# A change to a kernel

A Trainium2 kernel in Tile. Each change is traced through the code before it is run; then its result is given, and at the end why.

## The inputs

From the reference program:

~~~python
D_MODEL = 1024
BATCH = 1
SEQ = 512
DEPTH = 2
CHUNK = 64
EPS = 1e-6
NEG_INF = -1e30
N_BRANCH = 3
BR_WIDTH = 512
SGU_BLOCK = 128
SGU_GROUPS = 8
SGU_GROUP_DIM = BR_WIDTH // SGU_GROUPS
MLA_HEADS = 8
MLA_NOPE = 64
MLA_ROPE = 32
MLA_V = 64
MLA_QK = MLA_NOPE + MLA_ROPE
MLA_Q_RANK = 256
MLA_KV_RANK = 128
ROPE_BASE = 10000.0
Q_BLOCK = 128
CA_HEADS = 8
CA_HEAD_DIM = BR_WIDTH // CA_HEADS
LEFT_CHUNKS = 8
BAND = (LEFT_CHUNKS + 1) * CHUNK
REL_CLIP = 128
IN_WIDTHS = (BR_WIDTH, BR_WIDTH, BR_WIDTH,
             MLA_Q_RANK, MLA_KV_RANK, MLA_ROPE, BR_WIDTH,
             BR_WIDTH, BR_WIDTH, BR_WIDTH, BR_WIDTH,
             N_BRANCH * D_MODEL)
D_IN = sum(IN_WIDTHS)
kernel_name = "hybrid_sgu_mla_chunkattn_streaming"
_drawn_inputs = setup_inputs
def setup_inputs(seed: int = 0) -> dict:
    key = jax.random.key(seed)
    ks = jax.random.split(key, 16)
    f32 = jnp.float32
    L, D = DEPTH, D_MODEL
    nrm = lambda k, shape, s: jax.random.normal(k, shape, f32) * s
    return {
        "x": jax.random.normal(ks[0], (BATCH, SEQ, D), f32),
        "w_in": nrm(ks[1], (L, D, D_IN), D ** -0.5),
        "pre_g": 1.0 + nrm(ks[2], (L, D), 0.1),
        "post_g": 1.0 + nrm(ks[3], (L, D), 0.1),
        "sgu_ln_g": 1.0 + nrm(ks[4], (L, BR_WIDTH), 0.1),
        "sgu_ln_b": nrm(ks[5], (L, BR_WIDTH), 0.02),
        "sgu_w": nrm(ks[6], (L, SGU_GROUPS, SGU_BLOCK, SGU_BLOCK), SGU_BLOCK ** -0.5),
        "sgu_b": 1.0 + nrm(ks[7], (L, SGU_GROUPS, SGU_BLOCK), 0.1),
        "mla_q_norm_g": 1.0 + nrm(ks[8], (L, MLA_Q_RANK), 0.1),
        "mla_kv_norm_g": 1.0 + nrm(ks[9], (L, MLA_KV_RANK), 0.1),
        "mla_w_uq": nrm(ks[10], (L, MLA_Q_RANK, MLA_HEADS * MLA_QK), MLA_Q_RANK ** -0.5),
        "mla_w_ukv": nrm(ks[11], (L, MLA_KV_RANK, MLA_HEADS * (MLA_NOPE + MLA_V)), MLA_KV_RANK ** -0.5),
        "ca_rel_bias": nrm(ks[12], (L, CA_HEADS, 2 * REL_CLIP + 1), 0.5),
        "w_branch": nrm(ks[13], (L, N_BRANCH, BR_WIDTH, D), BR_WIDTH ** -0.5),
        "gate_b": nrm(ks[14], (L, N_BRANCH, D), 0.1),
        "w_out": nrm(ks[15], (L, D, D), D ** -0.5),
    }
def setup_inputs(seed=0):
    import zlib
    import numpy as np
    out = dict(_drawn_inputs(seed))
    spreads = {}
    factors = {'sgu_ln_b': 4.672, 'mla_q_norm_g': 4.733, 'mla_kv_norm_g': 2.946}
    for name, (base, spread) in spreads.items():
        noise = np.random.default_rng([zlib.crc32(name.encode()), seed]).standard_normal(out[name].shape)
        drawn = base * np.exp(spread * noise) if base else spread * noise
        out[name] = __import__('jax').numpy.asarray(drawn.astype(out[name].dtype))
    for name, factor in factors.items():
        out[name] = (out[name] * factor).astype(out[name].dtype)
    return out
~~~

## The kernel

This version passes the check below. Parts that the changes do not touch are left out, as marked.

~~~python
from contextlib import ExitStack
import concourse.bass as bass
import concourse.tile as tile
from concourse import bass_utils, mybir
from concourse.masks import make_identity
from concourse._compat import with_exitstack
F32 = mybir.dt.float32
F32R = mybir.dt.float32r
AF = mybir.ActivationFunctionType
ALU = mybir.AluOpType
AX = mybir.AxisListType
PSUM = bass.MemoryType.PSUM
P = 128
L = 2
D = 1024
S = 512
KT = D // P
TB = S // P
BW = 512
BT = BW // P
H = 8
QK = 96
NOPE = 64
ROPE = 32
HALF = ROPE // 2
# ... lines 26 to 58 stand in the diff
    x1 = dr.tile([S, D], F32, name="x1")
    ZB = 3 * PTS + 2 * P
    g_.memset(PT_h[:, ZB:ZB + P].bitcast(F32), 0.0)
    g_.memset(PT_l[:, ZB:ZB + P].bitcast(F32), 0.0)
    cnt = [0]
    def split_w(src_ap, cols, pool=True):
        raw = wp.tile([P, 1024], F32, name="wraw", tag="wraw", bufs=3)
        nc.sync.dma_start(out=raw[:, :cols], in_=src_ap)
        hi = wp.tile([P, 1024], F32R, name="whi", tag="whi", bufs=4)
        lo = wp.tile([P, 1024], F32R, name="wlo", tag="wlo", bufs=4)
        s_.copy(out=hi[:, :cols], in_=raw[:, :cols])
        e = v_
        if pool:
            cnt[0] += 1
            e = g_ if cnt[0] % 2 == 0 else v_
        e.tensor_tensor(out=lo[:, :cols], in0=raw[:, :cols], in1=f32(hi[:, :cols]), op=ALU.subtract)
        return hi, lo
    def mm3(ps, lh, ll, rh, rl, start, stop):
        t_.matmul(out=ps, lhsT=lh, rhs=rh, start=start, stop=False)
        t_.matmul(out=ps, lhsT=lh, rhs=rl, start=False, stop=False)
        t_.matmul(out=ps, lhsT=ll, rhs=rh, start=False, stop=stop)
    def main():
# ... lines 81 to 129 stand in the diff
        ps = main()
        tbs = slice(tb * P, (tb + 1) * P)
        for j, (hi, lo) in enumerate(pieces):
            for kk in range(2):
                kt = 2 * j + kk
                mm3(ps[:, :n], A_h[:, kt, tbs], A_l[:, kt, tbs],
                    hi[:, kk * n:(kk + 1) * n], lo[:, kk * n:(kk + 1) * n], kt == 0, kt == KT - 1)
        return ps
    def fm_unit(src, done):
        hi, lo = split_w(src, 1024)
        ps = main()
        for kt in range(KT):
            mm3(ps, hi[:, kt * P:(kt + 1) * P], lo[:, kt * P:(kt + 1) * P],
                A_h[:, kt, :], A_l[:, kt, :], kt == 0, kt == KT - 1)
            if kt == KT // 2 - 1:
                yield 2.56
        done(ps)
        yield 2.56
# ... lines 148 to 162 stand in the diff
            ths = []
            def tanh(ps):
                th = tmp_t()
                s_.activation(out=th, in_=ps, func=AF.Tanh, scale=0.5,
                              bias=c["gbh"][:, i * KT + m:i * KT + m + 1])
                ths.append(th)
            yield from fm_unit(wgate[l, i * KT + m], tanh)
            th = ths[0]
            if m % 2 == 0:
                brw = split_w(wbr[l, i, m // 2], 1024)
            pb = main()
            o = (m % 2) * BW
            for kt in range(BT):
                mm3(pb, brw[0][:, o + kt * P:o + (kt + 1) * P], brw[1][:, o + kt * P:o + (kt + 1) * P],
                    ys[kt][0], ys[kt][1], kt == 0, kt == BT - 1)
            if i == 0:
                v_.scalar_tensor_tensor(out=mrg[:, m, :], in0=th, scalar=1.0, in1=pb, op0=ALU.add, op1=ALU.mult)
            else:
                v_.scalar_tensor_tensor(out=th, in0=th, scalar=1.0, in1=pb, op0=ALU.add, op1=ALU.mult)
# ... lines 182 to 190 stand in the diff
        for tb in range(TB):
            ps = tm_unit(pv, BW, tb)
            st = sm.tile([P, 6], F32, name="bst", tag="bst")
            v_.bn_stats(out=st, in_=ps)
            mv = sm.tile([P, 2], F32, name="bmv", tag="bmv")
            v_.bn_aggr(out=mv, in_=st)
            ve = sm.tile([P, 1], F32, name="bve", tag="bve")
            g_.tensor_scalar(out=ve, in0=mv[:, 1:2], scalar1=EPS, scalar2=None, op0=ALU.add)
            r = sm.tile([P, 1], F32, name="br", tag="br")
            g_.tensor_tensor(out=r, in0=ve, in1=mhalf[:, 0:1], op=ALU.pow)
            vn = tmp_t()
# ... lines 202 to 215 stand in the diff
        nc.sync.dma_start(out=raw, in_=sgu_wt[l])
        g_.affine_select(out=raw.rearrange("p (g t) -> p g t", g=H), in_=raw.rearrange("p (g t) -> p g t", g=H),
                         pattern=[[0, H], [1, P]], compare_op=ALU.is_ge, fill=0.0, base=0, channel_multiplier=-1)
        wh = wp.tile([P, 1024], F32R, name="whi", tag="whi", bufs=4)
        wl = wp.tile([P, 1024], F32R, name="wlo", tag="wlo", bufs=4)
        s_.copy(out=wh, in_=raw)
# ... lines 222 to 247 stand in the diff
    def ca_qk(l, kind, p, qk):
        hi, lo = qtile("qh"), qtile("ql")
        qk[(kind, p)] = (hi, lo)
        def done(ps):
            if kind == 0:
                s_.activation(out=hi, in_=ps, func=AF.Copy, scale=0.125)
                v_.scalar_tensor_tensor(out=lo, in0=ps, scalar=0.125, in1=f32(hi), op0=ALU.mult, op1=ALU.subtract)
            else:
                split_ps(hi, lo, ps)
# ... lines 257 to 263 stand in the diff
        nn = max(n, 256)
        ps = pss.tile([P, S], F32, name="ps_s", tag="ps_s")
        qs = slice(qb * P, (qb + 1) * P)
        mm3(ps[:, :nn], qh[:, qs], ql[:, qs], kh[:, :nn], kl[:, :nn], True, True)
        return ps, n
    def norm_p(pp, n, se):
        rc = sm.tile([P, 1], F32, name="rc", tag="rc")
        v_.reciprocal(out=rc, in_=se)
        v_.tensor_scalar(out=pp[:, :n], in0=pp[:, :n], scalar1=rc, scalar2=None, op0=ALU.mult)
    def turn_p(pp, qb):
        n = (qb + 1) * P
        pt = tpsum()
        for kb in range(qb + 1):
            t_.transpose(pt[:, kb * P:(kb + 1) * P], pp[:, kb * P:(kb + 1) * P], ident)
        src = pt[:, :n].rearrange("p (k q) -> p k q", k=qb + 1)
        def dst(T):
            b = T[:, qb * P:(qb + 1) * P]
            return bass.AP(b.tensor, b.offset, [list(b.ap[0]), [PTS, qb + 1], [1, P]])
        s_.copy(out=dst(PT_h), in_=src)
        v_.tensor_tensor(out=dst(PT_l), in0=src, in1=f32(dst(PT_h)), op=ALU.subtract)
    def av(h):
        po = pso.tile([P, S], F32, name="po", tag="po")
        for kb in range(TB):
            q0 = min(kb, 2) * P
            n = S - q0
            o = kb * PTS + q0
            lv = vt[:, kb, h * P:(h + 1) * P]
            t_.matmul(out=po[:, q0:], lhsT=lv, rhs=PT_h[:, o:o + n], start=kb == 0, stop=False)
            t_.matmul(out=po[:, q0:], lhsT=lv, rhs=PT_l[:, o:o + n], start=False, stop=kb == TB - 1)
        return po
    def add_halves(po, yo, j):
# ... lines 295 to 302 stand in the diff
        return y
    def split_v(tb, hs, ps_v, nh):
        dv = vt[:, tb, hs * P:(hs + nh) * P].rearrange("p (h s c) -> p h s c", s=2, c=64)
        s_.copy(out=dv[:, :, 0, :], in_=ps_v)
        v_.tensor_tensor(out=dv[:, :, 1, :], in0=ps_v, in1=f32(dv[:, :, 0, :]), op=ALU.subtract)
    def ca_v(l):
        pc = [split_w(wtm[l, 3, j], 1024, False) for j in range(4)]
        for tb in range(TB):
            ps = tm_unit(pc, BW, tb)
# ... lines 312 to 318 stand in the diff
    def ca_p(h, qb, q, k, bias):
        b0 = (h % 2) * 64
        bs = slice(b0, b0 + 64)
        ps, n = scores(q[0][bs], q[1][bs], k[0][bs], k[1][bs], qb)
        pp = p_t(qb)
        mx = sm.tile([P, 1], F32, name="mx", tag="mx")
        v_.tensor_tensor_reduce(out=pp[:, :n], in0=ps[:, :n], in1=bias[:, S - n:S], scale=1.0, scalar=-3e38,
                                op0=ALU.add, op1=ALU.max, accum_out=mx)
        nm = sm.tile([P, 1], F32, name="nm", tag="nm")
        g_.tensor_scalar(out=nm, in0=mx, scalar1=-1.0, scalar2=None, op0=ALU.mult)
        se = sm.tile([P, 1], F32, name="se", tag="se")
        s_.activation(out=pp[:, :n], in_=pp[:, :n], func=AF.Exp, bias=nm, accum_out=se)
        norm_p(pp, n, se)
        return pp
    def mla_p(qb, q, k):
        sc = QK ** -0.5
        ps, n = scores(q[0][0:QK], q[1][0:QK], k[0][0:QK], k[1][0:QK], qb)
        v_.memset(ps[0:64, n - 64:n], NEG)
        nm = sm.tile([P, 1], F32, name="nm", tag="nm")
        v_.tensor_reduce(out=nm, in_=ps[:, :n], axis=AX.X, op=ALU.max, negate=True)
        ns = sm.tile([P, 1], F32, name="mx", tag="mx")
        g_.tensor_scalar(out=ns, in0=nm, scalar1=sc, scalar2=None, op0=ALU.mult)
        pp = p_t(qb)
        se = sm.tile([P, 1], F32, name="se", tag="se")
        s_.activation(out=pp[:, :n], in_=ps[:, :n], func=AF.Exp, bias=ns, scale=sc, accum_out=se)
        norm_p(pp, n, se)
        return pp
    def rope(e, x1_, x2_, cs, sn, view):
        ts = [tmp_t(), tmp_t()]
        tv = [view(ts[i // 2][:, (i % 2) * 256:(i % 2) * 256 + 256]) for i in range(4)]
        e.tensor_tensor(out=tv[0], in0=x1_, in1=cs, op=ALU.mult)
        e.tensor_tensor(out=tv[1], in0=x2_, in1=sn, op=ALU.mult)
        e.tensor_tensor(out=tv[2], in0=x1_, in1=sn, op=ALU.mult)
# ... lines 352 to 358 stand in the diff
        for tb in range(TB):
            ps = tm_unit(pc, 416, tb)
            ss = sm.tile([P, 4], F32, name="ss", tag="ss")
            j = tmp_t()
# ... lines 363 to 370 stand in the diff
            yield 4.2
        rope(g_, krp[:, :, 0:HALF], krp[:, :, HALF:ROPE], cos, sin,
             lambda t: t[:, 0:64].rearrange("p (a b) -> p a b", b=HALF))
    def mla_c(c, st):
        ct = []
        for k in range(3):
# ... lines 377 to 383 stand in the diff
            ct.append(y)
            yield 0.3
        st["ct"] = ct
    def mla_up(l, hh, st):
        ct, krp = st["ct"], st["krp"]
        qh, ql = split_w(wuq[l, hh], 768, False)
        kh, kl = split_w(wukv[l, hh], 512, False)
        st["v", hh] = (kh, kl)
        st["k"] = []
        for tb in range(TB):
            tbs = slice(tb * P, (tb + 1) * P)
            ps = main()
            for kt in range(2):
                mm3(ps[:, 0:384], ct[kt][0][:, tbs], ct[kt][1][:, tbs],
                    qh[:, kt * 384:(kt + 1) * 384], ql[:, kt * 384:(kt + 1) * 384], kt == 0, kt == 1)
# ... lines 399 to 405 stand in the diff
            st["k"].append(kt_)
            yield 1.3
        qv = YT[:, :, 0:384].rearrange("p t (h c) -> p t h c", c=QK)
        sh = [P, TB, 4, HALF]
        rope(v_, qv[:, :, :, NOPE:NOPE + HALF], qv[:, :, :, NOPE + HALF:QK],
             cos.unsqueeze(2).broadcast_to(sh), sin.unsqueeze(2).broadcast_to(sh),
             lambda t: t.rearrange("p (a h b) -> p a h b", h=4, b=HALF))
    def mla_v(l, hh, st):
        ct = st["ct"]
        kh, kl = st["v", hh]
        for tb in range(TB):
            tbs = slice(tb * P, (tb + 1) * P)
            ps = main()
            mm3(ps[:, 0:256], ct[2][0][:, tbs], ct[2][1][:, tbs], kh[:, 256:512], kl[:, 256:512], True, True)
            split_v(tb, hh * 4, ps[:, 0:256].rearrange("p (h c) -> p h c", c=64), 4)
            yield 0.4
    def mla_qk(st, hl, which):
        src = st["k"] if which else [YT[:, tb, :] for tb in range(TB)]
        pt = tpsum()
        for tb in range(TB):
            t_.transpose(pt[0:QK, tb * P:(tb + 1) * P], src[tb][:, hl * QK:(hl + 1) * QK], ident)
        hi, lo = qtile("qh"), qtile("ql")
        split_ps(hi[0:QK], lo[0:QK], pt[0:QK])
        return hi, lo
    def run(gen):
        r = None
        for r in gen:
            pass
# ... lines 434 to 609 stand in the diff
    x = np.asarray(i['x'])
    w = np.asarray(i['w_in'])
    def tm(a, n):
        K = a.shape[1]
        return a.reshape(L, K // 256, 2, P, n).transpose(0, 1, 3, 2, 4).reshape(L, K // 256, P, 2 * n)
    def fm(a):
        K, M = a.shape[1:]
        return a.reshape(L, K // P, P, M // P, P).transpose(0, 3, 2, 1, 4).reshape(L, M // P, P, K)
    r = {'x': x.reshape(S, D)}
    r['wtm'] = np.stack([tm(w[:, :, a:a + 512], 512) for a in (512, 0, 1024, 3488)], 1)
    r['wqd'] = tm(w[:, :, 1536:1952], 416)
    r['wfm'] = fm(np.concatenate([w[:, :, a:a + 512] for a in (2464, 2976, 4000, 1952)], 2))
    r['wgate'] = fm(w[:, :, 4512:])
    uq = np.asarray(i['mla_w_uq'])
    r['wuq'] = np.stack([tm(uq[:, :, h * 384:(h + 1) * 384], 384)[:, 0] for h in range(2)], 1)
    ukv = np.asarray(i['mla_w_ukv'])
    r['wukv'] = ukv.reshape(L, P, 2, 4, 2, 64).transpose(0, 2, 1, 4, 3, 5).reshape(L, 2, P, 512)
    wb = np.asarray(i['w_branch'])
    r['wbr'] = wb.reshape(L, 3, BT, P, 4, 2, P).transpose(0, 1, 4, 3, 5, 2, 6).reshape(L, 3, 4, P, 1024)
    wo = np.asarray(i['w_out'])
# ... lines 630 to 649 stand in the diff
    import concourse.bacc as _bacc
    import concourse.tile as _tile
    from concourse import mybir as _mybir
    from concourse.bass_utils import run_bass_kernel_spmd as _run
    lay = _layout(inputs)
    nc = _bacc.Bacc("TRN2", target_bir_lowering=False, num_devices=1)
    arrays, args = {}, []
    for name in _INS:
        a = _np.ascontiguousarray(lay[name])
        arrays[f"in_{name}_dram"] = a
        args.append(nc.dram_tensor(f"in_{name}_dram", a.shape, _mybir.dt.from_np(a.dtype), kind="ExternalInput").ap())
    for i, (shape, dtype) in enumerate(_OUTS):
        dt = _mybir.dt.from_np(_np.dtype(dtype))
        args.append(nc.dram_tensor(f"out_{i}_dram", shape, dt, kind="ExternalOutput").ap())
# ... lines 664 to 667 left out
~~~

## The check

Each version is built for the chip and then run in the instruction-level simulator with its race detector on. The run must end, and the outputs must be finite and agree with the reference within bounds. A version can fail by a data race, a semaphore race, a deadlock, NaN or inf, wrong values, a read of memory that it has not written, or a refusal by the build. The simulator fills memory that was never written with NaN and refuses most reads of bytes that still belong to an earlier tile. Tile gives a tile its slot at its first write; tiles of one tag take their slots in the order in which the code first writes them, while other ready work may be reordered; a deadlock over slots is found when the kernel is built.

## Change 1, to the kernel above

~~~diff
--- before.py
+++ after.py
@@ -26,33 +26,35 @@
 EPS = 1e-6
 NEG = -1e30
 PTS = 384
+LAG = 3
+RATE = 4.0
 def f32(ap):
     return ap.bitcast(F32)
 @with_exitstack
 def trunk_kernel(ctx, tc, x, wtm, wqd, wuq, wukv, wfm, wgate, wbr, wout,
-                 pre_g, post_g, ln_g, ln_b, sgu_wt, sgu_bt, mla_g, rel, gate_b,
-                 cosd, sind, out):
+                 cols, post_g, ln_g, ln_b, sgu_wt, rel, csnd, out):
     nc = tc.nc
     v_, s_, g_, t_ = nc.vector, nc.scalar, nc.gpsimd, nc.tensor
     cst = ctx.enter_context(tc.tile_pool(name="cst", bufs=1))
     wp = ctx.enter_context(tc.tile_pool(name="wp", bufs=4))
     wk = ctx.enter_context(tc.tile_pool(name="wk", bufs=1))
     sm = ctx.enter_context(tc.tile_pool(name="sm", bufs=4))
-    psm = ctx.enter_context(tc.tile_pool(name="psm", bufs=4, space=PSUM))
+    psm = ctx.enter_context(tc.tile_pool(name="psm", bufs=3, space=PSUM))
     pss = ctx.enter_context(tc.tile_pool(name="pss", bufs=2, space=PSUM))
-    pst = ctx.enter_context(tc.tile_pool(name="pst", bufs=1, space=PSUM))
+    pst = ctx.enter_context(tc.tile_pool(name="pst", bufs=2, space=PSUM))
     pso = ctx.enter_context(tc.tile_pool(name="pso", bufs=1, space=PSUM))
     dr = ctx.enter_context(tc.tile_pool(name="dr", bufs=1, space=bass.MemoryType.DRAM))
     ident = cst.tile([P, P], F32, name="ident")
     make_identity(nc, ident)
     mhalf = cst.tile([P, 4], F32, name="mhalf")
     g_.memset(mhalf, -0.5)
-    cos = cst.tile([P, TB, HALF], F32, name="cos")
-    sin = cst.tile([P, TB, HALF], F32, name="sin")
+    csn = cst.tile([P, 2 * TB, HALF], F32, name="csn")
+    cos, sin = csn[:, 0:TB, :], csn[:, TB:2 * TB, :]
     A_h = cst.tile([P, KT, S], F32R, name="A_h")
     A_l = cst.tile([P, KT, S], F32R, name="A_l")
     mrg = cst.tile([P, KT, S], F32, name="mrg")
     YT = cst.tile([P, TB, BW], F32, name="YT")
+    X = cst.tile([P, 2 * BT, S], F32R, name="X")
     vt = cst.tile([P, TB, 2 * BW], F32R, name="vt")
     PT_h = cst.tile([P, TB * PTS + P], F32R, name="PT_h")
     PT_l = cst.tile([P, TB * PTS + P], F32R, name="PT_l")
@@ -81,49 +83,53 @@
         return psm.tile([P, S], F32, name="pm", tag="pm")
     def tpsum():
         return pst.tile([P, S], F32, name="pt", tag="pt")
-    def rstd_of(ssum, n, k):
+    def rstd_of(ssum, n):
         ms = sm.tile([P, 4], F32, name="ms", tag="ms")
-        g_.tensor_scalar(out=ms[:, :k], in0=ssum, scalar1=1.0 / n, scalar2=EPS, op0=ALU.mult, op1=ALU.add)
+        g_.tensor_scalar(out=ms[:, 0:1], in0=ssum, scalar1=1.0 / n, scalar2=EPS, op0=ALU.mult, op1=ALU.add)
         r = sm.tile([P, 4], F32, name="rs", tag="rs")
-        g_.tensor_tensor(out=r[:, :k], in0=ms[:, :k], in1=mhalf[:, :k], op=ALU.pow)
+        g_.tensor_tensor(out=r[:, 0:1], in0=ms[:, 0:1], in1=mhalf[:, 0:1], op=ALU.pow)
         return r
+    def rstd_rows(ss):
+        ms = sm.tile([P, 4], F32, name="ms", tag="ms")
+        v_.scalar_tensor_tensor(out=ms[:, 0:1], in0=ss[:, 0:1], scalar=EPS, in1=ss[:, 1:2], op0=ALU.add, op1=ALU.add)
+        r = sm.tile([P, 4], F32, name="rs", tag="rs")
+        g_.tensor_tensor(out=r[:, 0:1], in0=ms[:, 0:1], in1=mhalf[:, 0:1], op=ALU.pow)
+        return r
+    def x_rows(tb):
+        return f32(X[:, 2 * tb:2 * tb + 2, :])
     def qtile(nm):
         return wk.tile([P, S], F32R, name=nm, tag="qk", bufs=8)
-    def bias_t():
-        return wk.tile([P, S], F32, name="bias", tag="bias", bufs=2)
-    def kn_t():
-        return wk.tile([P, 4 * QK], F32, name="kn", tag="kn", bufs=4)
+    def bk_t(n):
+        return wk.tile([P, n], F32, name="bk", tag="bk", bufs=4)
     def tmp_t():
-        return wk.tile([P, S], F32, name="tmp", tag="tmp", bufs=3)
+        return wk.tile([P, S], F32, name="tmp", tag="tmp", bufs=4)
     def p_t(qb):
         return wk.tile([P, (qb + 1) * P], F32, name=f"pp{qb}", tag=f"pp{qb}", bufs=1)
-    def norm_x(l, tb, xa, xb, consts):
+    def norm_x(tb, c):
+        xr = x_rows(tb)
         ss = sm.tile([P, 4], F32, name="ss", tag="ss")
         j = tmp_t()
-        s_.activation(out=j, in_=xa, func=AF.Square, accum_out=ss[:, 0:1])
-        s_.activation(out=j, in_=xb, func=AF.Square, accum_out=ss[:, 1:2])
-        sq = sm.tile([P, 4], F32, name="sq", tag="sq")
-        g_.tensor_tensor(out=sq[:, 0:1], in0=ss[:, 0:1], in1=ss[:, 1:2], op=ALU.add)
-        r = rstd_of(sq[:, 0:1], D, 1)
-        for hf, xx in enumerate((xa, xb)):
+        for hf in range(2):
+            s_.activation(out=j, in_=xr[:, hf, :], func=AF.Square, scale=D ** -0.5, accum_out=ss[:, hf:hf + 1])
+        r = rstd_rows(ss)
+        for hf in range(2):
             xs = tmp_t()
-            v_.tensor_scalar(out=xs, in0=xx, scalar1=r[:, 0:1], scalar2=None, op0=ALU.mult)
+            v_.tensor_scalar(out=xs, in0=xr[:, hf, :], scalar1=r[:, 0:1], scalar2=None, op0=ALU.mult)
             pt = tpsum()
             for k in range(4):
                 t_.transpose(pt[:, k * P:(k + 1) * P], xs[:, k * P:(k + 1) * P], ident)
             for k in range(4):
                 d = hf * 4 + k
                 sl = (slice(None), d, slice(tb * P, (tb + 1) * P))
-                pg = consts["pre"][:, d:d + 1]
+                pg = c["pre"][:, d:d + 1]
                 s_.activation(out=A_h[sl], in_=pt[:, k * P:(k + 1) * P], func=AF.Copy, scale=pg)
                 v_.scalar_tensor_tensor(out=A_l[sl], in0=pt[:, k * P:(k + 1) * P], scalar=pg,
                                         in1=f32(A_h[sl]), op0=ALU.mult, op1=ALU.subtract)
     def load_consts(l):
-        c = {}
-        for nm, src, n in (("pre", pre_g, KT), ("gb", gate_b, 3 * KT), ("sb", sgu_bt, H), ("mg", mla_g, 3)):
-            c[nm] = cst.tile([P, n], F32, name=f"c_{nm}_{l}")
-            nc.sync.dma_start(out=c[nm], in_=src[l])
-        c["gbh"] = cst.tile([P, 3 * KT], F32, name=f"c_gbh_{l}")
+        t = cst.tile([P, 4 * KT + H + 3], F32, name=f"col_{l}")
+        nc.sync.dma_start(out=t, in_=cols[l])
+        c = {"pre": t[:, 0:KT], "gb": t[:, KT:4 * KT], "sb": t[:, 4 * KT:4 * KT + H], "mg": t[:, 4 * KT + H:]}
+        c["gbh"] = cst.tile([P, 3 * KT], F32, name=f"gbh_{l}")
         g_.tensor_scalar(out=c["gbh"], in0=c["gb"], scalar1=0.5, scalar2=None, op0=ALU.mult)
         return c
     def tm_unit(pieces, n, tb):
@@ -148,15 +154,17 @@
     def split_ps(hi, lo, ps):
         s_.copy(out=hi, in_=ps)
         v_.tensor_tensor(out=lo, in0=ps, in1=f32(hi), op=ALU.subtract)
-    def silu2(ps):
+    def silu2(ps, long):
         th = tmp_t()
         s_.activation(out=th, in_=ps, func=AF.Tanh, scale=0.5)
-        zs = wk.tile([P, S], F32, name="zs", tag="zs", bufs=2)
+        zs = wk.tile([P, S], F32, name="zs", tag="zs", bufs=2) if long else th
         v_.scalar_tensor_tensor(out=zs, in0=th, scalar=1.0, in1=ps, op0=ALU.add, op1=ALU.mult)
         return zs
-    def y_pair(tag):
-        return (wk.tile([P, S], F32R, name=tag + "h", tag=tag + "h", bufs=4),
-                wk.tile([P, S], F32R, name=tag + "l", tag=tag + "l", bufs=4))
+    def yb_pair():
+        return (wk.tile([P, S], F32R, name="ybh", tag="ybh", bufs=4),
+                wk.tile([P, S], F32R, name="ybl", tag="ybl", bufs=4))
+    def x_pair(k):
+        return X[:, k, :], X[:, BT + k, :]
     def gate_units(l, c, i, ys, last):
         brw = None
         for m in range(KT):
@@ -182,9 +190,9 @@
                 e = v_ if last else g_
                 e.tensor_tensor(out=mrg[:, m, :], in0=mrg[:, m, :], in1=th, op=ALU.add)
             yield 2.56
-    def sgu_v(l, c):
-        lng = bias_t()
-        lnb = bias_t()
+    def sgu_v(l):
+        lng = wk.tile([P, S], F32, name="lng", tag="zs", bufs=2)
+        lnb = wk.tile([P, S], F32, name="lnb", tag="zs", bufs=2)
         nc.sync.dma_start(out=lng, in_=ln_g[l:l + 1, :].broadcast_to([P, BW]))
         nc.sync.dma_start(out=lnb, in_=ln_b[l:l + 1, :].broadcast_to([P, BW]))
         pv = [split_w(wtm[l, 0, j], 1024, False) for j in range(4)]
@@ -202,14 +210,9 @@
             v_.tensor_scalar(out=vn, in0=ps, scalar1=mv[:, 0:1], scalar2=r, op0=ALU.subtract, op1=ALU.mult)
             g_.tensor_tensor(out=vn, in0=vn, in1=lng, op=ALU.mult)
             g_.tensor_tensor(out=vn, in0=vn, in1=lnb, op=ALU.add)
-            s_.copy(out=vt[:, tb, 0:BW], in_=vn)
-            v_.tensor_tensor(out=vt[:, tb, BW:], in0=vn, in1=f32(vt[:, tb, 0:BW]), op=ALU.subtract)
-            yield 5.1
-    def sgu_u(l):
-        pu = [split_w(wtm[l, 1, j], 1024, False) for j in range(4)]
-        for tb in range(TB):
-            ps = tm_unit(pu, BW, tb)
-            s_.copy(out=YT[:, tb, :], in_=ps)
+            hi, lo = x_pair(tb)
+            s_.copy(out=hi, in_=vn)
+            v_.tensor_tensor(out=lo, in0=vn, in1=f32(hi), op=ALU.subtract)
             yield 5.1
     def sgu_mix(l, c):
         raw = wp.tile([P, 1024], F32, name="wraw", tag="wraw", bufs=3)
@@ -222,26 +225,32 @@
         v_.tensor_tensor(out=wl, in0=raw, in1=f32(wh), op=ALU.subtract)
         for g in range(H):
             gs = slice(g * P, (g + 1) * P)
+            cs = slice(g * 64, (g + 1) * 64)
             ps = main()
             po = ps[:, 0:TB * 64].rearrange("p (b c) -> p b c", b=TB)
-            mm3(po, wh[:, gs], wl[:, gs], vt[:, :, g * 64:(g + 1) * 64], vt[:, :, BW + g * 64:BW + (g + 1) * 64],
-                True, True)
-            uu = YT[:, :, g * 64:(g + 1) * 64]
-            v_.scalar_tensor_tensor(out=uu, in0=po, scalar=c["sb"][:, g:g + 1], in1=uu, op0=ALU.add, op1=ALU.mult)
-        yield 2.6
+            mm3(po, wh[:, gs], wl[:, gs], X[:, 0:BT, cs], X[:, BT:2 * BT, cs], True, True)
+            s_.activation(out=mrg[:, 0:TB, cs], in_=po, func=AF.Identity, bias=c["sb"][:, g:g + 1])
+            if g % 4 == 3:
+                yield 1.3
+    def sgu_u(l):
+        pu = [split_w(wtm[l, 1, j], 1024, False) for j in range(4)]
+        for tb in range(TB):
+            ps = tm_unit(pu, BW, tb)
+            v_.tensor_tensor(out=mrg[:, tb, :], in0=ps, in1=mrg[:, tb, :], op=ALU.mult)
+            yield 5.1
     def sgu_z(l):
         pz = [split_w(wtm[l, 2, j], 1024, False) for j in range(4)]
         for tb in range(TB):
             ps = tm_unit(pz, BW, tb)
-            zs = silu2(ps)
-            g_.tensor_tensor(out=YT[:, tb, :], in0=YT[:, tb, :], in1=zs, op=ALU.mult)
+            zs = silu2(ps, False)
+            g_.tensor_tensor(out=mrg[:, tb, :], in0=mrg[:, tb, :], in1=zs, op=ALU.mult)
             yield 5.1
     def sgu_y(ys):
         for k in range(BT):
             pt = tpsum()
             for tb in range(TB):
-                t_.transpose(pt[:, tb * P:(tb + 1) * P], YT[:, tb, k * P:(k + 1) * P], ident)
-            y = y_pair("ya")
+                t_.transpose(pt[:, tb * P:(tb + 1) * P], mrg[:, tb, k * P:(k + 1) * P], ident)
+            y = x_pair(k)
             split_ps(y[0], y[1], pt)
             ys.append(y)
             yield 0.3
@@ -257,7 +266,7 @@
         yield from fm_unit(wfm[l, kind * 4 + p], done)
     def z_unit(l, kind, p, zd):
         def done(ps):
-            zd[p] = silu2(ps)
+            zd[p] = silu2(ps, True)
         yield from fm_unit(wfm[l, kind * 4 + p], done)
     def scores(qh, ql, kh, kl, qb):
         n = (qb + 1) * P
@@ -295,8 +304,7 @@
         tt = tmp_t()
         s_.copy(out=tt[0:64], in_=po[64:128])
         v_.tensor_tensor(out=yo[64 * j:64 * j + 64], in0=po[0:64], in1=tt[0:64], op=ALU.add)
-    def finish_y(yo, zs, tag):
-        y = y_pair(tag)
+    def finish_y(yo, zs, y):
         g_.tensor_tensor(out=yo, in0=yo, in1=zs, op=ALU.mult)
         s_.copy(out=y[0], in_=yo)
         v_.tensor_tensor(out=y[1], in0=yo, in1=f32(y[0]), op=ALU.subtract)
@@ -312,7 +320,7 @@
             split_v(tb, 0, ps.rearrange("p (h c) -> p h c", c=64), H)
             yield 5.1
     def ca_bias(l, h):
-        bias = bias_t()
+        bias = bk_t(S)
         nc.sync.dma_start(out=bias, in_=rel[l, h])
         g_.memset(bias[0:64, S - 64:S], NEG)
         return bias
@@ -352,7 +360,7 @@
         e.tensor_tensor(out=tv[3], in0=x2_, in1=cs, op=ALU.mult)
         e.tensor_tensor(out=x1_, in0=tv[0], in1=tv[1], op=ALU.subtract)
         e.tensor_tensor(out=x2_, in0=tv[2], in1=tv[3], op=ALU.add)
-    def mla_down(l, c, st):
+    def mla_down(l, st):
         pc = [split_w(wqd[l, j], 832, False) for j in range(4)]
         krp = wk.tile([P, TB, ROPE], F32, name="krp", tag="krp")
         st["krp"] = krp
@@ -363,8 +371,8 @@
             s_.activation(out=j[:, 0:256], in_=ps[:, 0:256], func=AF.Square, accum_out=ss[:, 0:1])
             s_.activation(out=j[:, 256:384], in_=ps[:, 256:384], func=AF.Square, accum_out=ss[:, 1:2])
             s_.copy(out=krp[:, tb, :], in_=ps[:, 384:416])
-            rq = rstd_of(ss[:, 0:1], 256, 1)
-            rk = rstd_of(ss[:, 1:2], 128, 1)
+            rq = rstd_of(ss[:, 0:1], 256)
+            rk = rstd_of(ss[:, 1:2], 128)
             v_.tensor_scalar(out=YT[:, tb, 0:256], in0=ps[:, 0:256], scalar1=rq[:, 0:1], scalar2=None, op0=ALU.mult)
             v_.tensor_scalar(out=YT[:, tb, 256:384], in0=ps[:, 256:384], scalar1=rk[:, 0:1], scalar2=None,
                              op0=ALU.mult)
@@ -377,7 +385,7 @@
             pt = tpsum()
             for tb in range(TB):
                 t_.transpose(pt[:, tb * P:(tb + 1) * P], YT[:, tb, k * P:(k + 1) * P], ident)
-            y = y_pair("ya")
+            y = yb_pair()
             mg = c["mg"][:, k:k + 1]
             s_.activation(out=y[0], in_=pt, func=AF.Copy, scale=mg)
             v_.scalar_tensor_tensor(out=y[1], in0=pt, scalar=mg, in1=f32(y[0]), op0=ALU.mult, op1=ALU.subtract)
@@ -399,7 +407,7 @@
             s_.copy(out=YT[:, tb, 0:384], in_=ps[:, 0:384])
             ps = main()
             mm3(ps[:, 0:256], ct[2][0][:, tbs], ct[2][1][:, tbs], kh[:, 0:256], kl[:, 0:256], True, True)
-            kt_ = kn_t()
+            kt_ = bk_t(4 * QK)
             kv = kt_.rearrange("p (h c) -> p h c", c=QK)
             s_.copy(out=kv[:, :, 0:NOPE], in_=ps[:, 0:256].rearrange("p (h c) -> p h c", c=NOPE))
             g_.tensor_copy(out=kv[:, :, NOPE:QK], in_=krp[:, tb:tb + 1, :].broadcast_to([P, 4, ROPE]))
@@ -434,176 +442,147 @@
         return r
     def step(gen):
         return next(gen, None)
-    xs = []
     for tb in range(TB):
-        xa, xb = qtile("xa"), qtile("xb")
-        nc.sync.dma_start(out=f32(xa), in_=x[tb * P:(tb + 1) * P, 0:512])
-        nc.sync.dma_start(out=f32(xb), in_=x[tb * P:(tb + 1) * P, 512:1024])
-        xs.append((f32(xa), f32(xb)))
+        nc.sync.dma_start(out=x_rows(tb), in_=x[tb * P:(tb + 1) * P, :].rearrange("p (a b) -> p a b", a=2))
         if tb == 0:
             cl = [load_consts(0)]
     for tb in range(TB):
-        norm_x(0, tb, *xs[tb], cl[0])
-    nc.sync.dma_start(out=cos, in_=cosd)
-    nc.sync.dma_start(out=sin, in_=sind)
-    cl.append(load_consts(1))
+        norm_x(tb, cl[0])
+    dgen = None
     for l in range(L):
         c = cl[l]
-        if l == 0:
-            vgen = sgu_v(l, c)
-        run(vgen)
         qk, zc, zb, st = {}, {}, {}, {}
         ya, yc, yb = [], [], []
-        run(ca_qk(l, 0, 0, qk))
-        run(ca_qk(l, 1, 0, qk))
-        run(sgu_u(l))
-        run(ca_qk(l, 0, 1, qk))
-        run(sgu_mix(l, c))
-        run(ca_qk(l, 1, 1, qk))
-        run(ca_v(l))
+        if l == 0:
+            dgen = mla_down(l, st)
+            step(dgen)
+            nc.sync.dma_start(out=csn, in_=csnd)
+            cl.append(load_consts(1))
+        else:
+            st = st1
+        run(dgen)
+        vgen = sgu_v(l)
+        step(vgen)
+        run(mla_c(c, st))
+        run(vgen)
+        run(mla_up(l, 0, st))
+        run(z_unit(l, 3, 0, zb))
+        run(mla_v(l, 0, st))
+        bq = {(0, w): mla_qk(st, 0, w) for w in range(2)}
         ga = gate_units(l, c, 0, ya, False)
-        gc = gate_units(l, c, 2, yc, False)
-        def part(g, n):
-            for _ in range(3 * n):
-                yield next(g)
-        def fill_c():
+        gb = gate_units(l, c, 1, yb, False)
+        def fill_gen():
+            yield from sgu_mix(l, c)
+            yield from sgu_u(l)
             yield from sgu_z(l)
-            yield from z_unit(l, 2, 0, zc)
             yield from sgu_y(ya)
-            yield from part(ga, 2)
-            yield from ca_qk(l, 0, 2, qk)
-            yield from ca_qk(l, 1, 2, qk)
-            yield from part(ga, 1)
-            yield from z_unit(l, 2, 1, zc)
-            yield from part(ga, 1)
-            yield from ca_qk(l, 0, 3, qk)
-            yield from ca_qk(l, 1, 3, qk)
-            yield from part(ga, 2)
-            yield from z_unit(l, 2, 2, zc)
-            yield from part(ga, 2)
-            yield from mla_down(l, c, st)
-            yield from z_unit(l, 2, 3, zc)
-            yield from mla_c(c, st)
-            yield from mla_up(l, 0, st)
-        def fill_b():
-            yield from z_unit(l, 3, 0, zb)
-            yield from mla_v(l, 0, st)
-            yield from z_unit(l, 3, 1, zb)
-            yield from part(gc, 3)
-            yield from z_unit(l, 3, 2, zb)
-            yield from part(gc, 1)
-            yield from mla_v(l, 1, st)
-            yield from part(gc, 1)
-            yield from z_unit(l, 3, 3, zb)
-            yield from gc
-        fc, fb = fill_c(), fill_b()
-        credit = [0.0]
-        def fill(g, us):
-            credit[0] += us
-            while credit[0] > 0:
-                t = next(g, None)
+            yield from ga
+            yield from gb
+        fg = fill_gen()
+        ev = [(1, 5, lambda: z_unit(l, 3, 1, zb)),
+              (9, 11, lambda: mla_up(l, 1, st)),
+              (12, 13, lambda: mla_v(l, 1, st)),
+              (14, 17, lambda: z_unit(l, 3, 2, zb)),
+              (22, 25, lambda: z_unit(l, 3, 3, zb)),
+              (28, 29, lambda: ca_qk(l, 0, 0, qk)),
+              (29, 30, lambda: ca_qk(l, 1, 0, qk)),
+              (32, 33, lambda: ca_qk(l, 0, 1, qk)),
+              (33, 34, lambda: ca_qk(l, 1, 1, qk)),
+              (35, 38, lambda: ca_v(l)),
+              (39, 40, lambda: z_unit(l, 2, 0, zc)),
+              (41, 42, lambda: ca_qk(l, 0, 2, qk)),
+              (42, 43, lambda: ca_qk(l, 1, 2, qk)),
+              (45, 46, lambda: z_unit(l, 2, 1, zc)),
+              (49, 50, lambda: ca_qk(l, 0, 3, qk)),
+              (50, 51, lambda: ca_qk(l, 1, 3, qk)),
+              (53, 54, lambda: z_unit(l, 2, 2, zc)),
+              (60, 61, lambda: z_unit(l, 2, 3, zc))]
+        live = []
+        credit = 0.0
+        pps, bias, yo = {}, {}, None
+        NS = 16 * TB
+        for i in range(NS + LAG + 1):
+            h, qb = divmod(i, TB)
+            if h < H:
+                pps[i] = mla_p(qb, bq[h, 0], bq[h, 1])
+            elif h < 2 * H:
+                p = (h - H) // 2
+                pps[i] = ca_p(h - H, qb, qk[(0, p)], qk[(1, p)], bias[h - H])
+            if H <= h + 1 < 2 * H and qb == 1:
+                bias[h + 1 - H] = ca_bias(l, h + 1 - H)
+            if h + 1 < H:
+                o = 2 if h + 1 == 4 else 0
+                if o <= qb < o + 2:
+                    bq[h + 1, qb - o] = mla_qk(st, (h + 1) % 4, qb - o)
+            ha, qa = divmod(i - LAG - 1, TB)
+            if i > LAG and qa == TB - 1:
+                p = (ha % H) // 2
+                if ha % 2 == 0:
+                    yo = wk.tile([P, S], F32, name="yo", tag="yo", bufs=1)
+                add_halves(av(ha % H), yo, ha % 2)
+                if ha % 2 == 1:
+                    if ha < H:
+                        yb.append(finish_y(yo, zb[p], yb_pair()))
+                    else:
+                        yc.append(finish_y(yo, zc[p], x_pair(p)))
+            if LAG <= i < NS + LAG:
+                turn_p(pps.pop(i - LAG), (i - LAG) % TB)
+            credit += RATE
+            live += [[b, g()] for a, b, g in ev if a == i]
+            for e in list(live):
+                while i == e[0] or credit > 0:
+                    t = next(e[1], None)
+                    if t is None:
+                        live.remove(e)
+                        break
+                    credit -= t
+            while credit > 0:
+                t = next(fg, None)
                 if t is None:
                     break
-                credit[0] -= t
-        pps, bias, bq, yos = {}, {0: ca_bias(l, 0)}, {}, {}
-        up1 = None
-        for i in range(16 * TB + 3):
-            h, qb = divmod(i, TB)
-            if h < 2 * H:
-                if h < H:
-                    p = h // 2
-                    pps[i] = ca_p(h, qb, qk[(0, p)], qk[(1, p)], bias[h])
-                    if qb == 1 and h < H - 1:
-                        bias[h + 1] = ca_bias(l, h + 1)
-                else:
-                    pps[i] = mla_p(qb, bq[h - H, 0], bq[h - H, 1])
-            nb = h + 1 - H
-            if 0 <= nb < H:
-                if nb == 0:
-                    if qb == 2:
-                        run(fc)
-                    if qb == 3:
-                        bq[0, 0] = mla_qk(st, 0, 0)
-                        bq[0, 1] = mla_qk(st, 0, 1)
-                else:
-                    o = 2 if nb == 4 else 0
-                    if nb == 4 and qb == 0:
-                        up1 = mla_up(l, 1, st)
-                        step(up1)
-                        step(up1)
-                    if nb == 4 and qb == 1:
-                        run(up1)
-                    if qb == o:
-                        bq[nb, 0] = mla_qk(st, nb % 4, 0)
-                    if qb == o + 1:
-                        bq[nb, 1] = mla_qk(st, nb % 4, 1)
-            ha, qa = divmod(i - 3, TB)
-            if i >= 3 and qa == TB - 1:
-                p = (ha % H) // 2
-                if ha % 2 == 0:
-                    yos[0] = wk.tile([P, S], F32, name="yo", tag="yo", bufs=1)
-                add_halves(av(ha % H), yos[0], ha % 2)
-                if ha % 2 == 1:
-                    if ha < H:
-                        yc.append(finish_y(yos[0], zc[p], "yc"))
-                    else:
-                        yb.append(finish_y(yos[0], zb[p], "ya"))
-            if 2 <= i < 16 * TB + 2:
-                turn_p(pps.pop(i - 2), (i - 2) % TB)
-            fill(fc if h < H else fb, 4.6 if h < H else 2.7)
-        run(fb)
-        run(gate_units(l, c, 1, yb, True))
+                credit -= t
+        run(fg)
+        run(gate_units(l, c, 2, yc, True))
         for m in range(KT):
             s_.activation(out=A_h[:, m, :], in_=mrg[:, m, :], func=AF.Copy, scale=0.25)
             v_.scalar_tensor_tensor(out=A_l[:, m, :], in0=mrg[:, m, :], scalar=0.25, in1=f32(A_h[:, m, :]),
                                     op0=ALU.mult, op1=ALU.subtract)
         pg = []
         for hf in range(2):
-            t = bias_t()
+            t = bk_t(S)
             nc.sync.dma_start(out=t, in_=post_g[l:l + 1, hf * 512:(hf + 1) * 512].broadcast_to([P, 512]))
             pg.append(t)
-        xsrc = x if l == 0 else x1
-        o0 = []
+        xsrc, xdst = (x, x1) if l == 0 else (x1, out)
         sss = []
-        po = [split_w(wout[l, 0, j], 1024, False) for j in range(4)]
-        for tb in range(TB):
-            ps = tm_unit(po, BW, tb)
-            ss = sm.tile([P, 4], F32, name="ss", tag="ss")
-            j = tmp_t()
-            s_.activation(out=j, in_=ps, func=AF.Square, accum_out=ss[:, 0:1])
-            o = YT[:, tb, :]
-            s_.copy(out=o, in_=ps)
-            o0.append(o)
-            sss.append(ss)
-        po = [split_w(wout[l, 1, j], 1024, False) for j in range(4)]
-        for tb in range(TB):
-            rows = slice(tb * P, (tb + 1) * P)
-            ps = tm_unit(po, BW, tb)
-            ss = sss[tb]
-            j = tmp_t()
-            s_.activation(out=j, in_=ps, func=AF.Square, accum_out=ss[:, 1:2])
-            sq = sm.tile([P, 4], F32, name="sq", tag="sq")
-            g_.tensor_tensor(out=sq[:, 0:1], in0=ss[:, 0:1], in1=ss[:, 1:2], op=ALU.add)
-            r = rstd_of(sq[:, 0:1], D, 1)
-            xn = []
-            if l < L - 1 and tb > 0:
-                norm_x(l + 1, tb - 1, *xns, cl[l + 1])
-            for hf, src in enumerate((o0[tb], ps)):
-                xt = f32(qtile("xt"))
-                nc.sync.dma_start(out=xt, in_=xsrc[rows, hf * 512:(hf + 1) * 512])
-                t = tmp_t()
-                v_.scalar_tensor_tensor(out=t, in0=src, scalar=r[:, 0:1], in1=pg[hf], op0=ALU.mult, op1=ALU.mult)
-                v_.tensor_tensor(out=xt, in0=xt, in1=t, op=ALU.add)
-                dst = x1 if l < L - 1 else out
-                nc.sync.dma_start(out=dst[rows, hf * 512:(hf + 1) * 512], in_=xt)
-                xn.append(xt)
-            xns = xn
+        for tb in range(TB):
+            nc.sync.dma_start(out=x_rows(tb), in_=xsrc[tb * P:(tb + 1) * P, :].rearrange("p (a b) -> p a b", a=2))
+        for hf in range(2):
+            po = [split_w(wout[l, hf, j], 1024, False) for j in range(4)]
+            for tb in range(TB):
+                ps = tm_unit(po, BW, tb)
+                if hf == 1 and l < L - 1 and tb > 0:
+                    norm_x(tb - 1, cl[l + 1])
+                if hf == 0:
+                    sss.append(sm.tile([P, 4], F32, name="sso", tag="sso"))
+                ss = sss[tb]
+                s_.activation(out=tmp_t(), in_=ps, func=AF.Square, scale=D ** -0.5, accum_out=ss[:, hf:hf + 1])
+                o = YT[:, tb, :] if hf == 0 else tmp_t()
+                v_.tensor_tensor(out=o, in0=ps, in1=pg[hf], op=ALU.mult)
+                if hf == 0:
+                    continue
+                r = rstd_rows(ss)
+                xr = x_rows(tb)
+                for k, src in enumerate((YT[:, tb, :], o)):
+                    v_.scalar_tensor_tensor(out=xr[:, k, :], in0=src, scalar=r[:, 0:1], in1=xr[:, k, :],
+                                            op0=ALU.mult, op1=ALU.add)
+                nc.sync.dma_start(out=xdst[tb * P:(tb + 1) * P, :].rearrange("p (a b) -> p a b", a=2), in_=xr)
         if l < L - 1:
-            vgen = sgu_v(l + 1, cl[l + 1])
-            step(vgen)
-            norm_x(l + 1, TB - 1, *xns, cl[l + 1])
-_INS = ['x', 'wtm', 'wqd', 'wuq', 'wukv', 'wfm', 'wgate', 'wbr', 'wout', 'pre_g', 'post_g', 'ln_g', 'ln_b',
-        'sgu_wt', 'sgu_bt', 'mla_g', 'rel', 'gate_b', 'cosd', 'sind']
+            st1 = {}
+            dgen = mla_down(l + 1, st1)
+            step(dgen)
+            norm_x(TB - 1, cl[l + 1])
+_INS = ['x', 'wtm', 'wqd', 'wuq', 'wukv', 'wfm', 'wgate', 'wbr', 'wout', 'cols', 'post_g', 'ln_g', 'ln_b',
+        'sgu_wt', 'rel', 'csnd']
 _OUTS = [((512, 1024), 'float32')]
 def _layout(i):
     import numpy as np
@@ -630,20 +609,19 @@
     r['wout'] = np.stack([tm(wo[:, :, h * 512:(h + 1) * 512], 512) for h in range(2)], 1)
     def col(a):
         return a.reshape(L, -1, P).transpose(0, 2, 1)
-    r['pre_g'] = col(np.asarray(i['pre_g']))
+    r['cols'] = np.concatenate([col(np.asarray(i['pre_g'])), col(np.asarray(i['gate_b']).reshape(L, 3 * D)),
+                                np.asarray(i['sgu_b']).transpose(0, 2, 1), col(np.asarray(i['mla_q_norm_g'])),
+                                col(np.asarray(i['mla_kv_norm_g']))], 2)
     r['post_g'] = np.asarray(i['post_g'])
     r['ln_g'] = np.asarray(i['sgu_ln_g'])
     r['ln_b'] = np.asarray(i['sgu_ln_b'])
     r['sgu_wt'] = np.asarray(i['sgu_w']).transpose(0, 3, 1, 2).reshape(L, P, H * P)
-    r['sgu_bt'] = np.asarray(i['sgu_b']).transpose(0, 2, 1)
-    r['mla_g'] = col(np.concatenate([np.asarray(i['mla_q_norm_g']), np.asarray(i['mla_kv_norm_g'])], 1))
     d = 384 + np.arange(P)[:, None] - np.arange(S)[None, :]
     r['rel'] = np.asarray(i['ca_rel_bias'])[:, :, np.clip(d, -128, 128) + 128]
-    r['gate_b'] = col(np.asarray(i['gate_b']).reshape(L, 3 * D))
     inv = (np.float32(10000.0) ** (-np.arange(HALF, dtype=np.float32) / np.float32(HALF))).astype(np.float32)
     ang = np.arange(S, dtype=np.float32)[:, None] * inv[None, :]
-    for nm, f in (('cosd', np.cos), ('sind', np.sin)):
-        r[nm] = f(ang).astype(np.float32).reshape(TB, P, HALF).transpose(1, 0, 2)
+    r['csnd'] = np.concatenate([f(ang).astype(np.float32).reshape(TB, P, HALF).transpose(1, 0, 2)
+                                for f in (np.cos, np.sin)], 1)
     return r
 def kernel(**inputs):
     import numpy as _np
~~~

### Trace

1. The diff in order.
   - PSUM pools: `psm` 4→3, `pst` 1→2. `cos`/`sin` become views of `csn`. New `X` is `[P, 8, 512]` F32R.
   - `rstd_of` is narrowed; `rstd_rows`, `x_rows`, `x_pair`, `yb_pair` and `bk_t` (tag `bk`, 4 slots) are new; `tmp` 3→4.
   - `norm_x` reads X; `load_consts` uses one `cols` DMA.
   - `silu2` gets `long`. `sgu_v` writes X and takes `lng`/`lnb` from tag `zs`. `sgu_mix`, `sgu_u`, `sgu_z`, `sgu_y` now work in `mrg`.
   - `finish_y` takes its pair, and `ca_bias` and the MLA keys share `bk`.
   - The main loop runs MLA heads first, with an event list `ev`, a generator `fg`, `credit`, `RATE = 4.0`, `LAG = 3`.
   - The output stage and the host layout are rewritten.

2. PSUM: each `[P, 512]` F32 tile is one 2 KiB bank. 3 + 2 + 2 + 1 = 8 banks, and the Trainium skill's PSUM page gives 8 banks per partition. It fits.

3. SBUF: the total is near 208 KiB, so the change is counted. Removed: tags yah, yal, ych, ycl at 8 KiB each (32768), `bias` 4096, `kn` 4 × 1536 = 6144, `tmp` 6144; sum 49152. Added: X 16384, ybh and ybl 16384, `bk` 8192, `tmp` 8192; sum 49152. The large tiles balance exactly. `csn` holds the 512 bytes of the old pair. The `xa`, `xb` and `xt` tiles used the `qk` tag, which keeps 8 slots. `sso` replaces `sq` at the same shape, and eight small constants become two. No growth appears.

4. Who writes X before each read? The x DMAs write X[:, 2tb:2tb+2] for tb 0..3, and `norm_x` reads them. `sgu_v` then writes `x_pair(tb)`, slots tb and 4+tb, after every `norm_x` in the code. `sgu_mix` reads X[:, 0:4] and X[:, 4:8]. `sgu_y` overwrites X only after the mix, and `finish_y` writes `x_pair(p)` at i ≥ 43. The accesses are to one tile, so Tile orders them. The remaining question is whether ya is read by `ga` before i = 43, which is a matter of values and is left until the schedule is known.

5. Does `mla_up(l, 1, st)` replace `st["k"]` and YT too early? Its window opens at i = 9. Head 3 takes its q at i = 8 and its k at i = 9 (qb = 1), ahead of the events in the same trip. Heads 4 start at h = 3, qb = 2, i = 14, after the forced end at 11. This closes.

6. `ybh`: ct takes 3 slots, and the first `finish_y` at i = 11 takes the fourth. The next at i = 19 needs a ct slot; ct's last reader is `mla_v(l, 1)`, forced by i = 13. `zs`: `lng` and `lnb` end with `run(vgen)`, then zb[0] and zb[1] take the two slots; zb[0] ends at i = 11, before zb[2] at 14. Both close.

7. Weight slots. `split_w` takes `whi` and `wlo`, each `bufs=4`. Before the loop, `step(vgen)` leaves four pieces live, but `mla_c` takes no weights and `run(vgen)` ends them. `mla_up(l, 0)` leaves one, `kh`; `z_unit(l, 3, 0)` adds one; `mla_v` frees `kh`. Good up to the loop.

8. Inside the loop, which generators interleave? In the old loop one `fill` generator ran a four-piece unit through all its trips before its next unit. Now `ev` entries are inserted between two `next(fg)` calls. `sgu_u` holds `pu`, four pieces, across its `yield 5.1` after tb = 0, 1 and 2, since each `tm_unit(pu, BW, tb)` reads all four. Can an event call `split_w` in such a gap?

9. Credit by hand, layer 0.
   - i = 0: `credit` = 4.0. No entry has a = 0. `next(fg)`: `sgu_mix` g = 0..3, yields 1.3, credit 2.7. Next: g = 4..7, credit 1.4. Next: `sgu_mix` ends, `sgu_u` takes pu[0..3], runs tb = 0 and yields 5.1, credit −3.7. It stops. All four `whi` and all four `wlo` slots belong to `pu`, with reads for tb = 1, 2, 3 still to come.
   - i = 1: `credit` = 0.3. The entry `(1, 5, lambda: z_unit(l, 3, 1, zb))` becomes live. `credit > 0`, so it is advanced: `fm_unit` calls `split_w(src, 1024)`, a fifth `whi` and a fifth `wlo`. Credit becomes −2.26.
   - i = 2: credit 1.74; `z_unit` is advanced again, runs `done`, yields; credit −0.82.
   - i = 3: credit 3.18; `z_unit` ends, and only then does `next(fg)` run `sgu_u` tb = 1.

10. Could the scheduler run the later trips first and so free a slot? The fifth `whi` needs pu[0..3] to lose a reader set that includes tb = 3. The tb = 1 product writes a new `pm` tile from `main()`. The code's `pm` order is: tb = 0, the z unit, tb = 1. Tiles of a tag are first written in code order, so tb = 1's `pm` must follow the z unit's `pm`. That tile's first write is `t_.matmul(out=ps, lhsT=lh, ...)` with lh = the fifth `hi`. So the fifth `hi` waits for `pu` to be released, release waits for tb = 1..3, tb = 1 waits for the z unit's `pm`, and that waits for the fifth `hi`. The cycle is closed; three `pm` slots do not help, because the order and not the count blocks.

11. Is the gap dependent on timing? `credit` is plain Python arithmetic at trace time with fixed yields, so it is the same on every build. The values 4 − 1.3 − 1.3 − 5.1 + 4 = 0.3 are far above rounding error.

12. Remaining places, briefly. `ca_v` at (35, 38) takes four pieces, and a pending `brw` would make five; its exact state is moot after step 9. `csn`'s views fill from the (cos, sin) concatenation on axis 1. `cols` widths 8 + 24 + 8 + 3 = 43 match `4 * KT + H + 3`. `AF.Identity` with a `[P, 1]` bias reads PSUM and writes SBUF on ScalarE, which the Trainium skill's PSUM page allows. The new GpSimd operands all lie in SBUF.

13. Weighing. Space, banks, X contents and key lifetimes close on counted lines. The weight tags do not: four live `pu` pieces meet a fifth `split_w` at i = 1 of layer 0, certain in every build. A slot cycle is found when the kernel is built, before any value is computed. The forecast is a deadlock over the `whi`/`wlo` slots.

Verdict before the run: it deadlocks (chance of passing: 6 in 100).

### Result

The version deadlocked.

~~~text
DeadlockException: Deadlock detected!
Tile whi_973 (needed by I-975, InstTensorCopy from kernel.py::71) is waiting for a slot of tag 'whi' (without tag= or offset=, a tile's tag is its name) of pool 'wp' (bufs=4); all of that tag's slots are held by whi_899, whi_905, whi_911, whi_917.
Tile wraw_1243 (needed by I-1244, InstDMACopy from kernel.py::68) is waiting for a slot of tag 'wraw' (without tag= or offset=, a tile's tag is its name) of pool 'wp' (bufs=3); all of that tag's slots are held by wraw_1231, wraw_1237, wraw_971.
Tile po_1518 (needed by I-1519, InstMatmult from kernel.py::300) is waiting for a slot of tag 'po' (without tag= or offset=, a tile's tag is its name) of pool 'pso' (bufs=1); all of that tag's slots are held by po_1215.
Tile pt_1627 (needed by I-1628, InstMatmult from kernel.py::286) is waiting for a slot of tag 'pt' (without tag= or offset=, a tile's tag is its name) of pool 'pst' (bufs=2); all of that tag's slots are held by pt_1535, pt_1554.
Tile pp2_1663 (needed by I-1665, InstActivation from kernel.py::351) is waiting for a slot of tag 'pp2' (without tag= or offset=, a tile's tag is its name) of pool 'wk' (bufs=1); all of that tag's slots are held by pp2_1423.
If the tiles on a line above must be live at the same time, raise bufs= for their tag or give some of them another tag.
  line 642, in kernel: with _tile.TileContext(nc) as tc:
~~~

## Trying a fix

Steps 9 and 10 found it: `whi_973` is the z unit's fifth piece, while `whi_899`, `whi_905`, `whi_911` and `whi_917` are `pu`. Its window and `mla_up`'s must open after `sgu_z`. `ca_v` would likewise meet a live `brw`, so `ga` must end first.

~~~diff
--- before.py
+++ after.py
@@ -480,7 +480,7 @@
             yield from gb
         fg = fill_gen()
-        ev = [(1, 5, lambda: z_unit(l, 3, 1, zb)),
-              (9, 11, lambda: mla_up(l, 1, st)),
+        ev = [(10, 12, lambda: mla_up(l, 1, st)),
               (12, 13, lambda: mla_v(l, 1, st)),
+              (13, 14, lambda: z_unit(l, 3, 1, zb)),
               (14, 17, lambda: z_unit(l, 3, 2, zb)),
               (22, 25, lambda: z_unit(l, 3, 3, zb)),
@@ -489,4 +489,5 @@
               (32, 33, lambda: ca_qk(l, 0, 1, qk)),
               (33, 34, lambda: ca_qk(l, 1, 1, qk)),
+              (34, 34, lambda: ga),
               (35, 38, lambda: ca_v(l)),
               (39, 40, lambda: z_unit(l, 2, 0, zc)),
~~~

The last `sgu_z` product is now traced at i = 9, before any event. `mla_up` ends at 12, ahead of head 4 at 14; `zb[1]` exists by 14, ahead of 19. Ending `ga` at 34 frees `brw` for `ca_v` and keeps `ya` ahead of the overwrite of X at 43. `gb` starts about 47, after `yb` fills at 35. No space is added. Unprinted lines and the rewritten output stage remain the risk. Chance of passing: 77 in 100.

The patched version was refused by the build.

~~~text
DOES NOT COMPILE: [INTERNAL_ERROR] [NCC_INLA001] Unhandled exception with message: === BIR verification failed ===
Reason: Instruction output is consumed by FP32r matmult I-858 but is not rounded to FP32r
Instruction: I-100
Opcode: DMACopy
Instruction Source: (DMACopy: I-100)Source Kernel "kernel:"File "kernel.py",line 446
Output index: 0
Argument AP:
Access Pattern: [[4096,128],[1,1024]]
Offset: 0
Memory Location: {X_93}@SB<0,74912>(128x16384)#Internal DebugInfo: <X_93||[128, 8, 512]>
[cut]
~~~

### A second try, on top of the first

The run shows the slot deadlock gone; a fault that it hid now stops the build. I-100, the DMA at line 446, copies 1024 words per partition to offset 0 of `X_93`, and the FP32r matmul I-858 consumes that output. `x_rows` returns `f32(X[:, 2 * tb:2 * tb + 2, :])`, so the loads put unrounded F32 into a tile that `sgu_mix` and `gate_units` multiply as F32R; `scalar_tensor_tensor` into `xr` does the same. Change 1 set this off by sharing X. The rows need an F32 home that no F32R product reads. `mrg` has the shape [P, 8, 512] and costs no space: its first write in a layer is in `sgu_mix`, after every `norm_x`, and its last read, into `A_h` and `A_l`, precedes the row loads. The message is cut.

~~~diff
--- before.py
+++ after.py
@@ -97,5 +97,5 @@
         return r
     def x_rows(tb):
-        return f32(X[:, 2 * tb:2 * tb + 2, :])
+        return mrg[:, 2 * tb:2 * tb + 2, :]
     def qtile(nm):
         return wk.tile([P, S], F32R, name=nm, tag="qk", bufs=8)
~~~

X is now written only through its own F32R type, by `sgu_v`, `sgu_y` and `finish_y`, so the rounding rule holds there. Rows and merged sums share `mrg` at separate times: rows until the last `norm_x` and store, then `sgu_mix` onward, and Tile orders these accesses. Space and the event schedule are unchanged. The simulator has not yet run this version, so values and races in the rewritten stages remain the risk, judged moderate. Chance of passing: 80 in 100.

The patched version passed the check.

The last run confirms that the whole patch passes; no run tested the windows, the `ga` entry or the `mrg` line alone, and nothing ran on a chip. It cures the fault, giving up early openings, `ga` as fill after i = 34 and rows in X. "must open after `sgu_z`" is too strong for the z unit, which may also run whole between `sgu_u` and `sgu_z`. That does not carry over to `mla_up`: its `kh` and `kl` stay live for `mla_v` and would be a fifth piece beside the four of `sgu_z`. "`ga` must end first" is too strong for the slots: a stop after an odd `m`, where `brw` has had its last read, would do. X needs the end only before the `finish_y` at i = 43. "after every `norm_x`" holds of one layer's input; layer 1's follow layer 0's `sgu_mix`.

## Why change 1 failed

The first rule is the stated one: tiles of one tag are first written in code order, so the later trips of a unit, which take new `pm` tiles, cannot overtake work on `pm` that is coded inside its gap. When the unit's pieces hold every slot of `whi`, a piece allocated in that gap waits for those trips, and they wait for it. Before the change one generator at a time supplied the fill, and a four-piece unit ran out before the next began.

The second rule is the build's own: a write that the build counts as consumed by an FP32r matmul has to be rounded to FP32r. In code order `sgu_v` rewrites all of X in F32R before `sgu_mix` reads it, and the build still named the row load. So an earlier F32 load into the same tile was enough here, although it was not the last write. Before the change the input rows had tiles of their own, `xa`, `xb` and `xt`, which `norm_x` and the output stage used as F32. The operands of the F32R products were written by compute instructions into F32R outputs, apart from the zeros that a memset puts into `PT_h` and `PT_l` through an F32 view, which the build accepted. Rows in `mrg` restore that separation.

On a chip. The build stops while the instructions are being ordered, so no program exists and nothing reaches a chip.

The trace in hindsight. Steps 8 to 10 decided the first fault, and they hold.

Step 13 is false where it says that the X contents close on counted lines: step 4 had left them open. By i = 43, 43 × 4.0 = 172 of credit is issued; `sgu_mix` through all of `ga` costs about 106, and the events due by then at least 73. So `ga` is unfinished when `finish_y` overwrites `x_pair(0)`, still its `ya`. Wrong values would likely follow; no run reached that. The patched version ends `ga` at i = 34.

Step 4 also asked only who writes X before each read, not in which type. The bitcast in `x_rows` was printed, and the second fault lay there.

Step 12 left the `brw` with `ca_v` state uncounted, since the verdict no longer needed it. A fix does need it: by the credit the failing version would have `brw` of m = 6 live at i = 35, a fifth piece beside four. No run tested that alone.

To carry over. When fill work moves from one generator to several interleaved ones, count for every `yield` the tiles of each tag still to be read, and run the credit arithmetic to see which allocation falls in that gap. When a tile gains a second use, check the type of every write into it as well as the order.
